# A change to a kernel

A Trainium2 kernel in Tile. Each change is traced through the code before it is run; then its result is given, and at the end why.

## The inputs

From the reference program:

~~~python
D_MODEL = 1024
BATCH = 1
SEQ = 1024
DEPTH = 1
N_META = 16
BLOCK_Q = 128
SB_HEADS = 8
SB_HEAD_DIM = 64
SB_WIDTH = SB_HEADS * SB_HEAD_DIM
DSA_HEADS = 8
DSA_HEAD_DIM = 64
DSA_WIDTH = DSA_HEADS * DSA_HEAD_DIM
IDX_HEADS = 8
IDX_DIM = 64
TOPK_MAX = 256
REL_BUCKETS = 32
REL_MAX_DIST = 128
LN_EPS = 1e-5
DEEPNORM_ALPHA = (2.0 * DEPTH) ** 0.25
DEEPNORM_BETA = (8.0 * DEPTH) ** -0.25
COLS = [SB_WIDTH, SB_WIDTH, SB_WIDTH, SB_WIDTH,
        DSA_WIDTH, DSA_HEAD_DIM, DSA_HEAD_DIM, DSA_WIDTH,
        IDX_HEADS * IDX_DIM, IDX_DIM, IDX_HEADS,
        D_MODEL, D_MODEL]
IN_COLS = sum(COLS)
kernel_name = "hybrid_stickbreak_dsa_gated"
_drawn_inputs = setup_inputs
def setup_inputs(seed: int = 0) -> dict:
    key = jax.random.key(seed)
    ks = jax.random.split(key, 16)
    f32 = jnp.float32
    n = lambda k, shape, s: (jax.random.normal(k, shape, f32) * s).astype(f32)
    return {
        "x": n(ks[0], (BATCH, SEQ, D_MODEL), 1.0),
        "meta_tokens": n(ks[1], (N_META, D_MODEL), 1.0),
        "ln_in_g": 1.0 + n(ks[2], (D_MODEL,), 0.02),
        "ln_in_b": n(ks[3], (D_MODEL,), 0.02),
        "rel_bias": n(ks[4], (REL_BUCKETS, DSA_HEADS), 0.5),
        "w_in": n(ks[5], (DEPTH, D_MODEL, IN_COLS), D_MODEL ** -0.5),
        "b_gate": n(ks[6], (DEPTH, 2 * D_MODEL), 0.02),
        "idx_kn_g": 1.0 + n(ks[7], (DEPTH, IDX_DIM), 0.02),
        "idx_kn_b": n(ks[8], (DEPTH, IDX_DIM), 0.02),
        "w_pa": n(ks[9], (DEPTH, SB_WIDTH, D_MODEL), SB_WIDTH ** -0.5 * DEEPNORM_BETA),
        "w_pb": n(ks[10], (DEPTH, DSA_WIDTH, D_MODEL), DSA_WIDTH ** -0.5 * DEEPNORM_BETA),
        "w_o": n(ks[11], (DEPTH, D_MODEL, D_MODEL), D_MODEL ** -0.5 * DEEPNORM_BETA),
        "ln_g": 1.0 + n(ks[12], (DEPTH, D_MODEL), 0.02),
        "ln_b": n(ks[13], (DEPTH, D_MODEL), 0.02),
    }
def setup_inputs(seed=0):
    import zlib
    import numpy as np
    out = dict(_drawn_inputs(seed))
    spreads = {}
    factors = {'meta_tokens': 8.0,
     'ln_in_g': 2.77,
     'ln_in_b': 2.962,
     'rel_bias': 8.0,
     'b_gate': 8.0,
     'idx_kn_g': 8.0,
     'idx_kn_b': 8.0,
     'w_pb': 4.227,
     'ln_g': 2.892,
     'ln_b': 2.747}
    for name, (base, spread) in spreads.items():
        noise = np.random.default_rng([zlib.crc32(name.encode()), seed]).standard_normal(out[name].shape)
        drawn = base * np.exp(spread * noise) if base else spread * noise
        out[name] = __import__('jax').numpy.asarray(drawn.astype(out[name].dtype))
    for name, factor in factors.items():
        out[name] = (out[name] * factor).astype(out[name].dtype)
    return out
~~~

## The kernel

This version passes the check below. Parts that the changes do not touch are left out, as marked.

~~~python
from contextlib import ExitStack
import concourse.bass as bass
import concourse.tile as tile
from concourse import mybir
from concourse._compat import with_exitstack
from concourse.masks import make_identity
F32 = mybir.dt.float32
F32R = mybir.dt.float32r
BF16 = mybir.dt.bfloat16
I32 = mybir.dt.int32
I16 = mybir.dt.int16
U16 = mybir.dt.uint16
AF = mybir.ActivationFunctionType
ALU = mybir.AluOpType
AX = mybir.AxisListType
PSUM = bass.MemoryType.PSUM
DRAM = bass.MemoryType.DRAM
D = 1024
KT = 8
NM = 16
S = 1024
T = S + NM
NB = 8
TOPK = 256
EPS = 1e-5
ALPHA = 2.0 ** 0.25
WI_SCALE = 8 ** -0.5 * 64 ** -0.5
FILL = -3.4028234663852886e38
BIG = 1e30
NBW = 400
NF = 127 + NBW
MM = 1.0 / 2400
TR = 0.107
HA = 0.8
HB = 0.25
HC = 0.2
TK_END = 22
LAT_A = 0.0
LEAD_A = 2
LEAD_B = 2
LAT_B = 0.0
VA1 = 0.95
VB1 = 1.0
SA1 = 0.6
SB1 = 0.6
GATES_A = (1, 2, 2, 1)
GATES_B = (1, 1, 1, 2)
DSA0 = 0.0
Q_A, K_A, V_A, Z_A, Q_B, KV_B, Z_B, QI, KI, GA, GB = 0, 4, 8, 12, 16, 20, 21, 25, 29, 30, 38
N_WT = 46
def w_in_starts():
    st = [128 * i for i in range(25)]
    st += [3200 + 128 * i for i in range(4)]
    st += [3712]
    st += [3784 + 128 * i for i in range(16)]
    return st
def weave(*parts):
    live = [[g, max(total, 1e-6), a, b, 0.0] for g, total, a, b in parts]
    while live:
        p = min(live, key=lambda q: q[2] + (q[3] - q[2]) * q[4] / q[1])
        c = next(p[0], None)
        if c is None:
            live.remove(p)
        else:
            p[4] += c
def spread(total, own, want):
    lo, hi = 0.0, 1e3
    for _ in range(60):
        f = (lo + hi) / 2
        if sum(max(0.0, f * w - o) for o, w in zip(own, want)) < total:
            lo = f
        else:
            hi = f
    return [max(0.0, lo * w - o) for o, w in zip(own, want)]
class Feed:
    def __init__(self, gen):
        self.gen, self.owed = gen, 0.0
    def take(self, amount):
        self.owed += amount
        while self.owed > 1e-9:
            c = next(self.gen, None)
            if c is None:
                return
            self.owed -= c
            yield c
    def rest(self):
        yield from self.gen
def chain(*gens):
    for g in gens:
        yield from g
def run(gen):
    for _ in gen:
        pass
def key_chunks(j):
# ... lines 95 to 99 left out
    for n in parts:
        if n < 256:
            out.append((k0 - (256 - n), 256, 256 - n))
        else:
            out.append((k0, n, 0))
        k0 += n
    return out
def off(j):
    return sum(T - 128 * i for i in range(j))
@with_exitstack
def layer_kernel(ctx: ExitStack, tc: tile.TileContext, x, meta, g_col, b_col, g_row, b_row, rel,
                 w_in, bgate, kn_g, kn_b, w_pa, w_pb, w_o, ln_g, ln_b, onehot, out):
    nc = tc.nc
    cst = ctx.enter_context(tc.tile_pool(name="cst", bufs=1))
    sb = ctx.enter_context(tc.tile_pool(name="sb", bufs=1))
    ps = ctx.enter_context(tc.tile_pool(name="ps", bufs=1, space=PSUM))
    dr = ctx.enter_context(tc.tile_pool(name="dr", bufs=1, space=DRAM))
    A, G, SY = nc.scalar, nc.gpsimd, nc.sync
    BUFS = dict(hT=8, wr=2, wh=3, wl=3, sm=4, sm2=9)
    pools = {}
    def open_pool(name, side="left", **bufs):
        pool = tc.tile_pool(name=name, bufs=1, reuse_waits="tile", side=side)
        p = pool.__enter__()
        for t, n in bufs.items():
            BUFS[t] = n
            pools[t] = p
        return pool, p
    def sbt(shape, dt, tag, name):
        return pools.get(tag, sb).tile(shape, dt, name=name, tag=tag, bufs=BUFS[tag])
    PSB = dict(pj=2, z=2, tr=3, pv=1)
    wk_pool, _ = open_pool("wk", sq=6, A=2, yt=1, gs=1)
    def after(ins, name):
        if name is not None:
            tc.add_manual_dep(ins.ins, name,
                              mybir.DependencyInfo(mybir.DependencyClass.NoSync, mybir.DependencyReason.DATA),
                              reason="program order")
    last_pe = [None]
    def pin(ins):
        after(ins, last_pe[0])
        last_pe[0] = ins.ins.name
    class Vector:
        mode, last = "free", None
        def __getattr__(self, op):
            def call(*args, **kw):
                ins = getattr(nc.vector, op)(*args, **kw)
                if self.mode != "free":
                    after(ins, self.last)
                if self.mode != "behind":
                    self.last = ins.ins.name
                return ins
            return call
    V = Vector()
    def mm(*args, **kw):
        pin(nc.tensor.matmul(*args, **kw))
    def tp(*args):
        pin(nc.tensor.transpose(*args))
    def pst(tag, name):
        return ps.tile([128, 512], F32, name=name, tag=tag, bufs=PSB[tag])
    def f(ap):
        return ap.bitcast(F32)
    ident = cst.tile([128, 128], F32, name="ident")
    make_identity(nc, ident)
    ident_h = cst.tile([128, 128], BF16, name="ident_h")
    V.tensor_copy(ident_h, ident)
    not_before = cst.tile([128, 128], BF16, name="not_before")
    V.memset(not_before, -30000.0)
    G.affine_select(not_before, not_before, [[-1, 128]], ALU.is_ge, 0.0, base=0, channel_multiplier=1)
    gc = cst.tile([128, KT], F32, name="gc")
    bc = cst.tile([128, KT], F32, name="bc")
    bg = cst.tile([128, 16], F32, name="bg")
    kg = cst.tile([128, 1], F32, name="kg")
    kb_ = cst.tile([128, 1], F32, name="kb_")
    tailm = cst.tile([128, 1], F32, name="tailm")
    st_all = cst.tile([128, NB + 1, 2], F32, name="st_all")
    eps = cst.tile([128, 1], F32, name="eps")
    V.memset(eps, EPS)
    def rstd_of(var):
        shape = list(var.shape)
        v, y, w = (sbt(shape, F32, "sm2", "v") for _ in range(3))
        A.activation(y, var, AF.Sqrt, bias=eps)
        V.tensor_scalar(v, var, EPS, None, op0=ALU.add)
        yield 0.3
        V.reciprocal(y, y)
        yield 0.2
        V.tensor_tensor(w, y, y, ALU.mult)
        yield 0.2
        V.tensor_tensor(w, w, v, ALU.mult)
        yield 0.2
        V.tensor_scalar(w, w, -0.5, 1.5, op0=ALU.mult, op1=ALU.add)
        yield 0.2
        V.tensor_tensor(var, y, w, ALU.mult)
        yield 0.2
    def moments(src, n, mv):
        s6 = sbt([128, 2, 6], F32, "sm", "s6")
        for hh in range(2):
            V.bn_stats(s6[:n, hh, :], src[:, 512 * hh:512 * hh + 512])
            yield 0.6
        V.bn_aggr(mv[:n], s6[:n])
        yield 0.1
    hT = [sbt([128, 2, T], F32R, "hT", f"hT{k}") for k in range(KT)]
    w0_pool, _ = open_pool("w0", side="right", wh0=2, wl0=2)
    def load_w(src, x=("", "")):
        out_ = []
        for i in range(2):
            raw = sbt([128, 512], F32, "wr", "wraw")
            SY.dma_start(raw, src[:, 512 * i:512 * i + 512])
            hi = sbt([128, 512], F32R, "wh" + x[i], "whi")
            lo = sbt([128, 512], F32R, "wl" + x[i], "wlo")
            A.activation(hi, raw, AF.Copy)
            G.tensor_tensor(lo, raw, f(hi), ALU.subtract)
            out_.append((hi, lo))
        return out_
    Q_CH = [(0, 0, 512), (1, 512, 512)]
    K_CH = [(0, 0, 348), (1, 348, 346), (2, 694, 346)]
    def projections(items, first=False):
        W, posts = {}, []
        for it, x in zip(items, ("00", ("", "")) if first else ()):
            W[it[0]] = load_w(w_in[it[0]], x)
            yield 0.0
        for i, (wt, chunks, evac, post) in enumerate(items):
            left = [it[0] for it in items[i:]]
            if wt not in W:
                W[wt] = load_w(w_in[wt])
            if len({n_ for n_ in left if n_ in W}) < 2:
                for n_ in left:
                    if n_ not in W:
                        W[n_] = load_w(w_in[n_])
                        break
            for ci, c0, n in chunks:
                p = pst("pj", "pj")
                for k in range(KT):
                    hi, lo = W[wt][k // 4]
                    wk = slice(128 * (k % 4), 128 * (k % 4) + 128)
                    mm(p[:, :n], hi[:, wk], hT[k][:, 0, c0:c0 + n], start=(k == 0), stop=False)
                    mm(p[:, :n], hi[:, wk], hT[k][:, 1, c0:c0 + n], start=False, stop=False)
                    mm(p[:, :n], lo[:, wk], hT[k][:, 0, c0:c0 + n], start=False, stop=(k == KT - 1))
                    yield 3 * n * MM
                    while k >= 2 and posts:
                        c = next(posts[0], None)
                        if c is not None:
                            yield c
                            break
                        posts.pop(0)
                evac(ci, c0, n, p)
            if post:
                posts.append(post())
        for g in posts:
            yield from g
    SQ, SK, VS, SIL = {}, {}, {}, {}
    def q_item(wt, scale, key, chunks=Q_CH):
        def evac(ci, c0, n, p):
            a = sbt([128, 2, 512], F32R, "A", "aq")
            A.activation(a[:, 0], p, AF.Copy, scale=scale)
            V.scalar_tensor_tensor(a[:, 1], p, scale, f(a[:, 0]), op0=ALU.mult, op1=ALU.subtract)
            SQ[key, ci] = []
            for h in range(2):
                t = sbt([128, 2, 512], F32R, "sq", "sq")
                for o in (0, 64):
                    SY.dma_start(f(t[o:o + 64]), f(a[64 * h:64 * h + 64]))
                SQ[key, ci].append(t)
        return wt, chunks, evac, None
    def k_item(wt, key, rows, extra=None, post=None):
        def evac(ci, c0, n, p):
            if ci == 0:
                SK[key] = [sbt([128, T], F32R, "sk", "sk") for _ in rows]
            cs = slice(c0, c0 + n)
            for t, r in zip(SK[key], rows):
                A.activation(t[0:64, cs], p[r:r + 64, :n], AF.Copy)
                V.tensor_tensor(t[64:128, cs], p[r:r + 64, :n], f(t[0:64, cs]), ALU.subtract)
            if extra:
                extra(ci, c0, n, p)
        return wt, K_CH, evac, post
    def v_tiles(vt, rows, dsts, flips):
        ph, pl = [0 if not fl else 64 for fl in flips], [64 if not fl else 0 for fl in flips]
        for t0, nt in ((0, 4), (4, 4)):
            p = pst("tr", "vtr")
            for i in range(nt):
                tp(p[:, 128 * i:128 * i + 128], vt[:, 128 * (t0 + i):128 * (t0 + i) + 128], ident)
            p3 = p.rearrange("p (t d) -> p t d", t=4)
            for r, dst, a, b in zip(rows, dsts, ph, pl):
                A.activation(dst[:, t0:t0 + nt, a:a + 64], p3[:, :, r:r + 64], AF.Copy)
                V.tensor_tensor(dst[:, t0:t0 + nt, b:b + 64], p3[:, :, r:r + 64],
                                f(dst[:, t0:t0 + nt, a:a + 64]), ALU.subtract)
            yield 4 * TR
        p = pst("tr", "vtr")
        tp(p[:, 0:128], vt[:, T - 128:T], ident)
        for r, dst, a, b in zip(rows, dsts, ph, pl):
            A.activation(dst[:, 8, a:a + 64], p[:, r:r + 64], AF.Copy, scale=tailm)
            V.scalar_tensor_tensor(dst[:, 8, b:b + 64], p[:, r:r + 64], tailm, f(dst[:, 8, a:a + 64]),
                                   op0=ALU.mult, op1=ALU.subtract)
        yield TR
    def v_item(m):
        vt = []
        def evac(ci, c0, n, p):
            if ci == 0:
                vt.append(sbt([128, T], F32, "A", "kv"))
            A.activation(vt[0][:, c0:c0 + n], p[:, :n], AF.Copy)
        def post():
            VS[m] = [sbt([128, 9, 128], F32R, "vs", "vs") for _ in range(2)]
            yield from v_tiles(vt[0], (0, 64), VS[m], (False, True))
        return V_A + m, K_CH, evac, post
    def z_item(m):
        def evac(ci, c0, n, p):
            t = sbt([128, 512], F32, "sil", "sil")
            A.activation(t, p, AF.Sigmoid)
            V.tensor_tensor(t, p, t, ALU.mult)
            SIL[m, ci] = t
        return Z_A + m, Q_CH, evac, None
    g_d = dr.tile([16, 128, S], F32, name="g_d")
    n_gates = [0]
    def gate_item():
        n_ = n_gates[0]
        n_gates[0] += 1
        def evac(ci, c0, n, p):
            t = sbt([128, 512], F32, "gs", "gs")
            A.activation(t, p, AF.Identity, bias=bg[:, n_:n_ + 1])
            SY.dma_start(g_d[n_][:, c0:c0 + n], t)
        return GA + n_, Q_CH, evac, None
    def qk(j, c0, n, q2, sk, mask=None):
        p = pst("z", "z")
        qs = slice(128 * (j % 4), 128 * (j % 4) + 128)
        mm(p[:, :n], q2[:, 0, qs], sk[:, c0:c0 + n], start=True, stop=False)
        if mask is not None:
            mm(p[:, mask:mask + 128], ident_h, not_before, start=False, stop=False)
        mm(p[:, :n], q2[:, 1, qs], sk[:, c0:c0 + n], start=False, stop=True)
        return p
    def qk_cost(j):
        return sum(2 * n * MM for _, n, _ in key_chunks(j))
    VST = []
    vtb = []
    def kv_evac(ci, c0, n, p):
        if ci == 0:
            vtb.append(sbt([128, T], F32, "A", "vtb"))
            V.memset(vtb[0][0:64], 0.0)
        A.activation(vtb[0][64:128, c0:c0 + n], p[64:128, :n], AF.Copy)
    def kv_post():
        VST.append(sbt([128, 9, 128], F32R, "vs", "vst"))
        yield from v_tiles(vtb[0], (64,), (VST[0],), (False,))
    ki = {}
    wsc = cst.tile([128, NB, 8], F32, name="wsc")
    m9 = cst.tile([128, 9], F32, name="m9")
    v9 = cst.tile([128, 9], F32, name="v9")
    def ki_evac(ci, c0, n, p):
        if ci == 0:
            ki["t"] = sbt([128, T], F32, "A", "kv")
        A.activation(ki["t"][:, c0:c0 + n], p[:, :n], AF.Copy)
    def ki_norm():
        kt, kn = ki["t"], kip.tile([128, 9, 72], F32, name="kn")
        V.memset(kn[:, 8, :], 0.0)
        for t0, nt in ((0, 4), (4, 4)):
            p = pst("tr", "ktr")
            for i in range(nt):
                tp(p[:, 128 * i:128 * i + 128], kt[:, 128 * (t0 + i):128 * (t0 + i) + 128], ident)
            A.activation(kn[:, t0:t0 + nt, :], p.rearrange("p (t d) -> p t d", t=4)[:, :, 0:72], AF.Copy)
        p = pst("tr", "ktr")
        tp(p[:NM, 0:128], kt[:, S:T], ident)
        A.activation(kn[:NM, 8, :], p[:NM, 0:72], AF.Copy)
        yield 9 * TR
        V.tensor_scalar(wsc, kn[:, 0:NB, 64:72], WI_SCALE, None, op0=ALU.mult)
        kx = kip.tile([128, 9, 64], F32, name="kx")
        kq = kip.tile([128, 9, 64], F32, name="kq")
        V.tensor_reduce(m9, kn[:, :, 0:64], AX.X, ALU.add)
        V.tensor_scalar(m9, m9, 1.0 / 64, None, op0=ALU.mult)
        V.tensor_tensor(kx, kn[:, :, 0:64], m9[:, :, None].to_broadcast([128, 9, 64]), ALU.subtract)
        V.tensor_tensor(kq, kx, kx, ALU.mult)
        V.tensor_reduce(v9, kq, AX.X, ALU.add)
        V.tensor_scalar(v9, v9, 1.0 / 64, None, op0=ALU.mult)
        run(rstd_of(v9))
        ki["k2"] = kip.tile([128, 9, 2, 64], F32, name="k2")
        for i in range(2):
            V.tensor_tensor(ki["k2"][:, :, i, :], kx, v9[:, :, None].to_broadcast([128, 9, 64]), ALU.mult)
    def ki_stack():
        k2 = ki["k2"]
        kf = kip.tile([128, T], F32, name="kf")
        for t0, nt in ((0, 4), (4, 4), (8, 1)):
            p = pst("tr", "ktr")
            for i in range(nt):
                w = NM if t0 + i == 8 else 128
                tp(p[:, 128 * i:128 * i + w], k2[:w, t0 + i].rearrange("p a d -> p (a d)"), ident[:w, :w])
            w = NM if t0 == 8 else 512
            A.activation(kf[:, 128 * t0:128 * t0 + w], p[:, :w], AF.Identity, scale=kg, bias=kb_)
        kh = kip.tile([128, T], F32R, name="kh")
        V.tensor_copy(kh, kf)
        V.tensor_copy(ski[0:64], kf[0:64])
        V.tensor_tensor(ski[64:128], kf[64:128], f(kh[64:128]), ALU.subtract)
        yield 9 * TR
    Q0, Q1 = [Q_CH[0]], [Q_CH[1]]
    todo = [q_item(QI, 1.0, "i0", Q0), (KI, K_CH, ki_evac, ki_norm), q_item(QI, 1.0, "i0", Q1)]
    g0 = gate_item()
    todo += [(g0[0], Q0, g0[2], ki_stack), (g0[0], Q1, g0[2], None)]
    todo += [q_item(QI + 1, 1.0, "i1"), q_item(QI + 2, 1.0, "i2"), q_item(QI + 3, 1.0, "i3")]
    def qkv(m):
        return [q_item(Q_A + m, 0.125, f"a{m}"), k_item(K_A + m, m, (0, 64)), v_item(m)]
    todo += qkv(0)
    for m in range(4):
        todo += [gate_item(), z_item(m)]
        if m < 3:
            todo += qkv(m + 1)
        else:
            todo += [q_item(Q_B, 0.125, "b0"), k_item(KV_B, "b", (0,), kv_evac, kv_post)]
        todo += [gate_item() for _ in range(GATES_A[m])]
    for m in range(4):
        if m < 3:
            todo += [q_item(Q_B + m + 1, 0.125, f"b{m + 1}")]
        todo += [gate_item() for _ in range(GATES_B[m])]
    assert n_gates[0] == 16
    pj = Feed(projections(todo, True))
    ln_pool, lnp = open_pool("ln", c=9, hf=4)
    xs = [sbt([128, D], F32, "c", "xt") for _ in range(NB)]
    mt = sbt([NM, D], F32, "c", "mt")
    mst = lnp.tile([128, 1, 2], F32, name="mst")
    def load_x(u, parts=1):
        for c0 in range(0, D, D // parts):
            SY.dma_start(xs[u][:, c0:c0 + D // parts], x[128 * u:128 * u + 128, c0:c0 + D // parts])
    def norm(u):
        mean, rstd = st_all[:, u, 0:1], st_all[:, u, 1:2]
        if u % 2:
            nb = sbt([128, 1], F32, "sm2", "nb")
            V.scalar_tensor_tensor(nb, mean, -1.0, rstd, op0=ALU.mult, op1=ALU.mult)
            A.activation(xs[u], xs[u], AF.Identity, scale=rstd, bias=nb)
        else:
            V.tensor_scalar(xs[u], xs[u], mean, rstd, op0=ALU.subtract, op1=ALU.mult)
    def to_hT(half):
        cols = slice(512 * half, 512 * half + 512)
        for k in range(KT):
            p = pst("tr", "xtr")
            for i in range(4):
                tp(p[:, 128 * i:128 * i + 128], xs[4 * half + i][:, 128 * k:128 * k + 128], ident)
            hf = sbt([128, 512], F32, "hf", "hf")
            A.activation(hf, p, AF.Identity, scale=gc[:, k:k + 1], bias=bc[:, k:k + 1])
            V.tensor_copy(hT[k][:, 0, cols], hf)
            (G if k % 2 else V).tensor_tensor(hT[k][:, 1, cols], hf, f(hT[k][:, 0, cols]), ALU.subtract)
            yield 4 * TR
    load_x(0, 2)
    SY.dma_start(gc, g_col)
    SY.dma_start(bc, b_col)
    for u in range(1, 4):
        load_x(u)
    next(pj.gen)
    for u in range(4, 6):
        load_x(u)
    next(pj.gen)
    for u in range(6, 8):
        load_x(u)
    SY.dma_start(mt, meta)
    SY.dma_start(bg, bgate)
    SY.dma_start(kg, kn_g)
    SY.dma_start(kb_, kn_b)
    def x_moments(*us):
        return chain(*[moments(xs[u], 128, st_all[:, u, :]) for u in us])
    def norms(*us):
        for u in us:
            norm(u)
            yield 0.7
    def mt_norm():
        V.memset(mst, 1.0)
        yield from moments(mt, NM, mst[:, 0])
        yield from rstd_of(mst[:, :, 1])
        V.tensor_scalar(mt, mt, mst[:NM, 0, 0:1], mst[:NM, 0, 1:2], op0=ALU.subtract, op1=ALU.mult)
        yield 0.7
    V.mode = "order"
    run(x_moments(0, 1))
    weave((rstd_of(st_all[:, 0:2, 1]), 1.3, 0, 0.6), (x_moments(2, 3), 2.6, 0, 1))
    weave((rstd_of(st_all[:, 2:4, 1]), 1.3, 0, 1), (norms(0, 1), 1.4, 0, 1))
    run(norms(2, 3))
    half = 512 * 24 * MM
    weave((to_hT(0), 32 * TR, 0, HA), (pj.take(half), half, HB, 1), (x_moments(4, 5, 6, 7), 5.2, HC, 1))
    weave((rstd_of(st_all[:, 4:8, 1]), 1.3, 0, 1))
    run(norms(4, 5, 6, 7))
    weave((to_hT(1), 32 * TR, 0, HA), (pj.take(694 * 24 * MM), 694 * 24 * MM, 0, 1), (mt_norm(), 3.3, 0, 1))
    V.memset(tailm, 1.0)
    G.affine_select(tailm, tailm, [[0, 1]], ALU.is_ge, 0.0, base=-112, channel_multiplier=1)
    relt = cst.tile([32, 8], F32, name="relt")
    oh = lnp.tile([32, NF], F32, name="oh")
    fd = dr.tile([128, 8, NF], F32, name="fd")
    rb = lnp.tile([8, NF], F32, name="rb")
    fd0 = dr.tile([8, NF], F32, name="fd0")
    def meta_hT():
        p = pst("tr", "mtr")
        for k in range(KT):
            tp(p[:, 16 * k:16 * k + 16], mt[:, 128 * k:128 * k + 128], ident[:NM, :NM])
        hm = lnp.tile([128, KT, NM], F32, name="hm")
        V.tensor_tensor(hm, p[:, 0:128].rearrange("p (k t) -> p k t", k=KT),
                        gc[:, :, None].to_broadcast([128, KT, NM]), ALU.mult)
        V.tensor_tensor(hm, hm, bc[:, :, None].to_broadcast([128, KT, NM]), ALU.add)
        for k in range(KT):
            G.tensor_copy(hT[k][:, 0, S:T], hm[:, k])
            G.tensor_tensor(hT[k][:, 1, S:T], hm[:, k], f(hT[k][:, 0, S:T]), ALU.subtract)
        yield 8 * TR
    run(meta_hT())
    V.mode = "free"
    SY.dma_start(relt, rel)
    SY.dma_start(oh, onehot)
    for c0, n in ((0, 512), (512, NF - 512)):
        p = pst("tr", "rbp")
        mm(p[:8, :n], relt, oh[:, c0:c0 + n], start=True, stop=True)
        A.activation(rb[:, c0:c0 + n], p[:8, :n], AF.Copy)
    SY.dma_start(fd0, rb)
    SY.dma_start(fd, fd0[None, :, :].to_broadcast([128, 8, NF]))
    ln_pool.__exit__(None, None, None)
    att_pool, attp = open_pool("att", scr=1)
    mk_all = attp.tile([128, off(NB)], BF16, name="mk_all")
    idx_pool, idxp = open_pool("idx", r=3)
    ski = idxp.tile([128, T], F32R, name="ski")
    sc = idxp.tile([128, off(NB)], F32, name="sc")
    sc_d = dr.tile([128, off(NB)], F32, name="sc_d")
    ki_pool, kip = open_pool("ki")
    run(pj.take((346 + 512 * 3) * 24 * MM + 18 * TR))
    ki_pool.__exit__(None, None, None)
    w0_pool.__exit__(None, None, None)
    kv_pool, _ = open_pool("kv", side="right", sk=3, vs=3)
    def score_of(j):
        return sc[:, off(j):off(j) + T - 128 * j]
    first = [True] * NB
    def idx_scores(m, c):
        for h in range(2):
            for j in range(4 * c, 4 * c + 4):
                s = score_of(j)
                w = wsc[:, j, 2 * m + h:2 * m + h + 1]
                for c0, n, sk in key_chunks(j):
                    z = qk(j, c0, n, SQ[f"i{m}", c][h], ski)
                    r = sbt([128, 512], F32, "r", "r")
                    A.activation(r[:, :n - sk], z[:, sk:n], AF.Relu)
                    o = c0 + sk - 128 * j
                    d = s[:, o:o + n - sk]
                    if first[j]:
                        V.tensor_scalar(d, r[:, :n - sk], w, 0.0, op0=ALU.mult, op1=ALU.add)
                    else:
                        V.scalar_tensor_tensor(d, r[:, :n - sk], w, d, op0=ALU.mult, op1=ALU.add)
                    yield 2 * n * MM
                first[j] = False
    fill = (512 * 8 + 1040 / 2) * 24 * MM
    weave((chain(*[idx_scores(m, c) for m in range(4) for c in range(2)]), 8 * sum(map(qk_cost, range(NB))), 0, 1),
          (pj.take(fill), fill, 0, 1))
    NK = NB - 1
    SM = [128, NK]
    cnt = cst.tile(SM, F32, name="cnt")
    hit = cst.tile(SM, F32, name="hit")
    sgn = cst.tile(SM, F32, name="sgn")
    ofs = cst.tile(SM, F32, name="ofs")
    lofs = cst.tile(SM, F32, name="lofs")
    need = cst.tile(SM, F32, name="need")
    cand = cst.tile(SM, F32, name="cand")
    top = cst.tile(SM, F32, name="top")
    rowm = cst.tile(SM, I32, name="rowm")
    thr = cst.tile(SM, I32, name="thr")
    thl = cst.tile(SM, I32, name="thl")
    xk = mk_all.bitcast(I16)
    yk = mk_all.bitcast(U16)
    def span(j):
        return slice(off(j), off(j) + T - 128 * j)
    def width(j):
        return T - 128 * j
    def count(src, col, j):
        scr = sbt([128, T], BF16, "scr", "scr")
        V.tensor_scalar(scr[:, :width(j)], src, col[:, j:j + 1], 0.0, op0=ALU.is_ge, op1=ALU.add,
                        accum_out=cnt[:, j:j + 1])
    zero7 = cst.tile(SM, F32, name="zero7")
# ... lines 558 to 575 left out
    def step(keys, b):
        for j in range(NK):
            count(keys[:, span(j)], cand, j)
            yield 1
        V.tensor_tensor(hit, cnt, need, ALU.is_ge)
        V.scalar_tensor_tensor(cand, hit, float(1 << b), cand, op0=ALU.mult, op1=ALU.add)
        V.tensor_scalar(cand, cand, -(2.0 ** (b - 1) if b else 1.0), None, op0=ALU.add)
    def low_halves():
        V.tensor_copy(top, cand)
# ... lines 585 to 599 left out
    def causal_mask(s):
        G.affine_select(s[:, 0:128], s[:, 0:128], [[1, 128]], ALU.is_ge, -BIG, base=0, channel_multiplier=-1)
# ... lines 602 to 620 left out
    def topk():
# ... lines 622 to 624 left out
        for b in range(15, -1, -1):
            yield from step(yk, b)
        V.tensor_copy(thr, top)
        V.tensor_copy(thl, cand)
# ... lines 629 to 633 left out
        for j in range(NK - 1, -1, -1):
            yield from select(j)
    TOPK_OPS = 33 * NK + 3 * NK
    def behind(gen):
        while True:
            V.mode = "behind"
            c = next(gen, None)
            V.mode = "free"
            if c is None:
                return
            yield c
    tk = Feed(behind(topk()))
    stk_pool, stkp = open_pool("stk", at=3, atl=3, ba=1, bb=1, sil=2, ys=2, se=1, c0=1, c1=1, c2=1, c3=1)
    ya_d = dr.tile([4, 128, S], F32, name="ya_d")
    at0 = stkp.tile([128, 3, 128], F32R, name="at0")
    V.tensor_scalar(at0[:, 2], ident, 0.0, None, op0=ALU.mult)
    CT = {}
    def stick_scores(m, h, pr):
        w0 = T - 256 * pr
        ct = CT[m, h, pr] = sbt([128, 2 * w0 - 128], F32, f"c{pr}", "ct")
        for bi in range(2):
            j, cb, w = 2 * pr + bi, bi * w0, w0 - 128 * bi
            bt = sbt([128, T - 128 * bi], F32, "bb" if bi else "ba", "bt")
            for ci, (c0, n, s) in enumerate(key_chunks(j)):
                z = qk(j, c0, n, SQ[f"a{m}", pr // 2][h], SK[m][h], s if ci == 0 else None)
                o = c0 + s - 128 * j
                A.activation(bt[:, o:o + n - s], z[:, s:n], AF.Sigmoid, scale=-1.0)
                A.activation(ct[:, cb + o:cb + o + n - s], z[:, s:n], AF.Sigmoid)
                yield 2 * n * MM
            V.tensor_tensor_scan(bt[:, :w], bt[:, :w], bt[:, :w], 1.0, ALU.mult, ALU.min)
            G.tensor_tensor(ct[:, cb + 1:cb + w], ct[:, cb + 1:cb + w], bt[:, :w - 1], ALU.mult)
    def evac_at(p, n):
        hi = sbt([128, 512], F32R, "at", "athi")
        lo = sbt([128, 512], F32R, "atl", "atlo")
        A.activation(hi[:, :n], p[:, :n], AF.Copy)
        V.tensor_tensor(lo[:, :n], p[:, :n], f(hi[:, :n]), ALU.subtract)
        return hi, lo
    def weigh(pv, groups, lat, lead):
        todo = []
        for i in range(len(groups) + lead + 1):
            if i < len(groups):
                c, hl = groups[i]()
                todo.append(hl)
                yield c + (lat if i == 1 else 0)
            for d in range(2):
                g = i - lead - d
                if not 0 <= g < len(groups):
                    continue
                for n_, (v, a) in enumerate(todo[g][d]):
                    mm(pv[:, 0:256], v, a, start=(g, d, n_) == (0, 0, 0),
                       stop=(d == 1 and g == len(groups) - 1 and n_ == len(todo[g][d]) - 1))
                yield len(todo[g][d]) * TR
    YS = {}
    def stick_values(m, h, pr):
        j0, w0, c = 2 * pr, T - 256 * pr, pr // 2
        ct, v = CT.pop((m, h, pr)), VS[m][h]
        slots = list(range(j0 + 1, 9))
        pv = pst("pv", "pv")
        def turn(s0):
            p = pst("tr", "atr")
            for i in range(2):
                kt_ = slots[s0 + i]
                ka = T - 128 if kt_ == 8 else 128 * kt_
                for bi in range(2):
                    o = bi * w0 + ka - 128 * (j0 + bi)
                    tp(p[:, 256 * i + 128 * bi:256 * i + 128 * bi + 128], ct[:, o:o + 128], ident)
            return evac_at(p, 512)
        def first():
            p = pst("tr", "atr")
            tp(p[:, 0:128], ct[:, 0:128], ident)
            A.activation(at0[:, 0], p[:, 0:128], AF.Copy)
            V.tensor_tensor(at0[:, 1], p[:, 0:128], f(at0[:, 0]), ALU.subtract)
            az = [bass.AP(tensor=at0.tensor, offset=at0.offset + 128 * i, ap=[[384, 128], [128 * (2 - i), 2], [1, 128]])
                  for i in range(2)]
            return TR, [[(v[:, j0, :], az[i])] for i in range(2)]
        def rest(s0):
            hl = turn(s0)
            return 4 * TR, [[(v[:, slots[s0 + i], :], t[:, 256 * i:256 * i + 256]) for i in range(2)] for t in hl]
        yield from weigh(pv, [first] + [lambda s0=s0: rest(s0) for s0 in range(0, len(slots), 2)], LAT_A, LEAD_A)
        if (m, c) not in YS:
            YS[m, c] = sbt([128, 512], F32, "ys", "ys")
        yc = YS[m, c][:, 256 * (pr % 2):256 * (pr % 2) + 256]
        a, b = 64 * h, 64 - 64 * h
        t = sbt([128, 256], F32, "yt", "yt")
        A.activation(t[a:a + 64], pv[b:b + 64, 0:256], AF.Copy)
        V.tensor_tensor(yc[a:a + 64], pv[a:a + 64, 0:256], t[a:a + 64], ALU.add)
        if h == 1:
            G.tensor_tensor(yc, yc, SIL[m, c][:, 256 * (pr % 2):256 * (pr % 2) + 256], ALU.mult)
            SY.dma_start(ya_d[m][:, 256 * pr:256 * pr + 256], yc)
    def stick_cost(pr):
        return sum(qk_cost(2 * pr + i) for i in range(2)), TR * (4 + 8 * (8 - 2 * pr))
    units = [(m, h, pr) for m in range(4) for h in range(2) for pr in range(4)]
    run(pj.take(1040 * 36 * MM))
    fill = 1040 * 24 * MM + 9 * TR
    weave((stick_scores(*units[0]), stick_cost(0)[0], 0, 0.6), (pj.take(fill), fill, 0, 1))
    def stick_busy(i):
        a, b = units[i][2], units[(i + 1) % len(units)][2]
        return 0.6 * (4 - a) + 0.5 + 2.08 * (T - 256 * b - 64) / 1000 + 2.0
    spare = [max(0.5, 12.0 - stick_busy(i)) for i in range(TK_END)] + [0.0] * (len(units) - TK_END)
    for i, u in enumerate(units):
        rows = 1024 * (3 + GATES_A[u[0]]) + (2080 if u[0] < 3 else 1040)
        total = (rows * 24 * MM + 9 * TR) + 2 * sum(sum(stick_cost(pr)) for pr in range(4))
        vc = stick_cost(u[2])[1]
        parts = [(stick_values(*u), vc + LAT_A, 0, VA1)]
        sc_ = 0
        if i + 1 < len(units):
            sc_ = stick_cost(units[i + 1][2])[0]
            parts.insert(0, (stick_scores(*units[i + 1]), sc_, 0, SA1))
        fill = max(0.0, total / 8 - vc - sc_)
        n_tk = (TOPK_OPS + 1) * spare[i] / sum(spare)
        weave(*parts, (pj.take(fill), fill, 0, 1), (tk.take(n_tk), n_tk, 0, 1))
    run(tk.rest())
    stk_pool.__exit__(None, None, None)
    dsa_pool, dsap = open_pool("dsa", at=3, atl=3, c=4, nbt=2, mb=4, mx=6, yb=1)
    yb_d = dr.tile([4, 128, S], F32, name="yb_d")
    LT, NBT, YB = {}, {}, {}
    def dsa_scores(m, j):
# ... lines 751 to 759 left out
        L = []
        for h in range(2):
            lt = sbt([128, T], F32, "c", "lt")
            for ci, (c0, n, s) in enumerate(chunks):
                z = qk(j, c0, n, SQ[f"b{m}", j // 4][h], SK["b"][0])
                o = c0 + s - 128 * j
                cost, n = 2 * n * MM, n - s
                if ci == 0:
                    mb = sbt([128, NBW], F32, "mb", "mb")
                    G.tensor_tensor(mb[:, :n], mk[:, :n], NBT[m][:, h, :n], ALU.add)
                    add, init = mb[:, :n], 3e38
                else:
                    add, init = mk[:, o:o + n], mxs[:, h, ci - 1:ci]
                V.tensor_tensor_reduce(lt[:, o:o + n], z[:, s:s + n], add, -1.0, init, ALU.add, ALU.min,
                                       mxs[:, h, ci:ci + 1])
                yield cost
            A.activation(lt[:, :w], lt[:, :w], AF.Exp, scale=-1.0, bias=mxs[:, h, len(chunks) - 1:len(chunks)],
                         accum_out=sm[:, h:h + 1])
            L.append(lt)
        V.reciprocal(sm, sm)
        LT[m, j] = L, sm
    def dsa_values(m, j):
        L, sm = LT.pop((m, j))
        slots = list(range(j, 9))
        pairs = [slots[i:i + 2] for i in range(0, len(slots), 2)]
        pv = pst("pv", "pv")
        def turn(sl):
            p = pst("tr", "ptr")
            for i, kt_ in enumerate(sl):
                o = (T - 128 if kt_ == 8 else 128 * kt_) - 128 * j
                for h in range(2):
                    tp(p[:, 256 * i + 128 * h:256 * i + 128 * h + 128], L[h][:, o:o + 128], ident)
            return evac_at(p, 256 * len(sl))
        def group(sl):
            hl = turn(sl)
            return 2 * TR * len(sl), [[(VST[0][:, kt_, :], t[:, 256 * i:256 * i + 256]) for i, kt_ in enumerate(sl)]
                                      for t in hl]
        yield from weigh(pv, [lambda sl=sl: group(sl) for sl in pairs], LAT_B, LEAD_B)
        for h in range(2):
            mm(pv[64 * h:64 * h + 64, 256:384], sm[:, h:h + 1].to_broadcast([128, 64]), ident, start=True, stop=True)
        yield 4 * TR
        if m not in YB:
            YB[m] = sbt([128, S], F32, "yb", "ybt")
# ... lines 803 to 810 left out
    def dsa_cost(j):
        return 2 * qk_cost(j), TR * (4 * (9 - j) + 4)
    units = [(m, j) for m in range(4) for j in range(NB - 1, -1, -1)]
    AHEAD = 1
    for u in units[:AHEAD]:
        weave((dsa_scores(*u), 1, 0, 1))
    def dsa_busy(j, nxt):
        return 0.65 * (9 - j) / 2 + 0.7 + sum(2 * (0.12 + n / 960) for _, n, _ in key_chunks(nxt)) + DSA0
    for i, u in enumerate(units):
        if u[1] == NB - 1:
            order = list(range(NB - 1, -1, -1)) + [NB - 1]
# ... lines 822 to 837 left out
    tl_pool, _ = open_pool("tl", gt=5, wh1=1, wl1=1, wo=4, rw=2, x0=1)
    zb_pool, _ = open_pool("zb", side="right", yb_=4)
    ya_pool, _ = open_pool("yap", ya_=4)
    yah, ybh = [], []
    def load_ya(m):
        t = sbt([128, 2, S], F32R, "ya_", "ya")
        for c in range(2):
            cs = slice(512 * c, 512 * c + 512)
            yr = sbt([128, 512], F32, "gt", "yr")
            SY.dma_start(yr, ya_d[m][:, cs])
            A.activation(t[:, 0, cs], yr, AF.Copy)
            V.tensor_tensor(t[:, 1, cs], yr, f(t[:, 0, cs]), ALU.subtract)
        yah.append(t)
# ... lines 851 to 866 left out
    run(projections([zb_item(m) for m in range(4)]))
    def branch(w, i, yh, c, tag):
        p = pst(tag, "br")
        cs = slice(512 * c, 512 * c + 512)
        hi, lo = w[i]
        for k in range(4):
            wk = slice(128 * k, 128 * k + 128)
            mm(p, hi[:, wk], yh[k][:, 0, cs], start=(k == 0), stop=False)
            mm(p, hi[:, wk], yh[k][:, 1, cs], start=False, stop=False)
            mm(p, lo[:, wk], yh[k][:, 0, cs], start=False, stop=(k == 3))
        return p
    def load_gate(n_, c):
        t = sbt([128, 512], F32, "gt", "gt")
        SY.dma_start(t, g_d[n_][:, 512 * c:512 * c + 512])
        A.activation(t, t, AF.Sigmoid)
        return t
    def load_wo(k, tag):
        t = sbt([128, 2, S], F32R, tag, "wo")
        for h_ in range(2):
            ws = slice(512 * h_, 512 * h_ + 512)
            raw = sbt([128, 512], F32, "wr" if k in (0, 1, 2, 3, 7) else "gt", "wraw")
            SY.dma_start(raw, w_o[k][:, ws])
            A.activation(t[:, 0, ws], raw, AF.Copy)
            V.tensor_tensor(t[:, 1, ws], raw, f(t[:, 0, ws]), ALU.subtract)
        return t
    def row_bc(src, tag, name):
        t = sbt([128, D], F32, tag, name)
        SY.dma_start(t, bass.AP(tensor=src.tensor, offset=src.offset, ap=[[0, 128], [1, D]]))
        return t
    agr = row_bc(g_row, "rw", "agr")
    abr = row_bc(b_row, "rw", "abr")
    def residual(u, tag):
        xr = sbt([128, D], F32, tag, "xr")
        SY.dma_start(xr, x[128 * u:128 * u + 128, :])
        E = G if u % 2 else V
        V.tensor_scalar(xr, xr, st_all[:, u, 0:1], st_all[:, u, 1:2], op0=ALU.subtract, op1=ALU.mult)
        E.tensor_tensor(xr, xr, agr, ALU.mult)
        E.tensor_tensor(xr, xr, abr, ALU.add)
        return xr
# ... lines 906 to 908 left out
    AH = 1
# ... lines 910 to 931 left out
    wo_pool, _ = open_pool("wo2", wo_=4)
# ... lines 933 to 935 left out
    end_pool, _ = open_pool("end", side="right", rows=2, xr=4)
# ... lines 937 to 939 left out
    def out_part(u, c0, n, p, ks):
        us = slice(128 * u, 128 * u + 128)
        cs = slice(c0, c0 + n)
        for k in ks:
            mm(p[:, :n], M[k][:, 0, us], wo[k][:, 0, cs], start=(k == 0), stop=False)
            mm(p[:, :n], M[k][:, 0, us], wo[k][:, 1, cs], start=False, stop=False)
            mm(p[:, :n], M[k][:, 1, us], wo[k][:, 0, cs], start=False, stop=(k == KT - 1))
# ... lines 947 to 950 left out
        for ci, (c0, n) in enumerate(cuts):
# ... lines 952 to 978 left out
def _arrays(inputs):
# ... lines 980 to 982 left out
    wt = np.stack([w[:, s:s + 128].reshape(KT, 128, 128).transpose(1, 0, 2).reshape(128, 1024)
                   for s in w_in_starts()])
    def br(v):
        v = v[0].reshape(4, 128, 4, 2, 128)
        return v.transpose(2, 1, 3, 0, 4).reshape(4, 128, 1024)
# ... lines 988 to 997 left out
    return {
# ... lines 999 to 1002 left out
        "kn_g": np.tile(a["idx_kn_g"][0], 2).reshape(128, 1), "kn_b": np.tile(a["idx_kn_b"][0], 2).reshape(128, 1),
# ... lines 1004 to 1006 left out
def kernel(**inputs):
# ... lines 1008 to 1012 left out
    for name, v in _arrays(inputs).items():
        v = np.ascontiguousarray(v)
        arrays[f"in_{name}_dram"] = v
        args.append(nc.dram_tensor(f"in_{name}_dram", v.shape, mybir.dt.from_np(v.dtype), kind="ExternalInput").ap())
    args.append(nc.dram_tensor("out_0_dram", (S, D), F32, kind="ExternalOutput").ap())
# ... lines 1018 to 1022 left out
~~~

## The check

Each version is built for the chip and then run in the instruction-level simulator with its race detector on. The run must end, and the outputs must be finite and agree with the reference within bounds. A version can fail by a data race, a semaphore race, a deadlock, NaN or inf, wrong values, a read of memory that it has not written, or a refusal by the build. The simulator fills memory that was never written with NaN and refuses most reads of bytes that still belong to an earlier tile. Tile gives a tile its slot at its first write; tiles of one tag take their slots in the order in which the code first writes them, while other ready work may be reordered; a deadlock over slots is found when the kernel is built. The race detector takes semaphore waits and drains, with what follows from them, as order. Queue order serves between TensorE's matmuls and transposes, except in the row-tile case below; on another engine it does not order a compute instruction's write after an earlier compute instruction's read, whatever the distance. It also counts as data races, when nothing orders them, two engines on one PSUM bank and 32-partition quadrant, reads included; two matmuls from different row tiles of one tiling mode into one bank and quadrant; and two Pool instructions in which different Q7 cores both read or both write the same 16 partitions, the cores being counted from each operand's start partition. A wait on an engine's compute instruction covers its earlier compute instructions. Most reads of SBUF or PSUM bytes last written under another tensor's name are refused, padding included.

## Change 1, to the kernel above

~~~diff
--- before.py
+++ after.py
@@ -31,20 +31,24 @@
 NF = 127 + NBW
 MM = 1.0 / 2400
 TR = 0.107
-HA = 0.8
-HB = 0.25
+HA = 0.3
+HB = 0.15
 HC = 0.2
+HD = 0.6
+HE = 1.0
+HF = 0.8
+HG = 0.6
 TK_END = 22
 LAT_A = 0.0
 LEAD_A = 2
 LEAD_B = 2
 LAT_B = 0.0
-VA1 = 0.95
+VA1 = 0.7
 VB1 = 1.0
 SA1 = 0.6
 SB1 = 0.6
-GATES_A = (1, 2, 2, 1)
-GATES_B = (1, 1, 1, 2)
+GATES_A = (1, 1, 1, 1)
+GATES_B = (1, 1, 1, 3)
 DSA0 = 0.0
 Q_A, K_A, V_A, Z_A, Q_B, KV_B, Z_B, QI, KI, GA, GB = 0, 4, 8, 12, 16, 20, 21, 25, 29, 30, 38
 N_WT = 46
@@ -197,7 +201,7 @@
         V.bn_aggr(mv[:n], s6[:n])
         yield 0.1
     hT = [sbt([128, 2, T], F32R, "hT", f"hT{k}") for k in range(KT)]
-    w0_pool, _ = open_pool("w0", side="right", wh0=2, wl0=2)
+    w0_pool, _ = open_pool("w0", side="right", wh0=6, wl0=6)
     def load_w(src, x=("", "")):
         out_ = []
         for i in range(2):
@@ -211,10 +215,18 @@
         return out_
     Q_CH = [(0, 0, 512), (1, 512, 512)]
     K_CH = [(0, 0, 348), (1, 348, 346), (2, 694, 346)]
+    def product(w, p, o, c0, n):
+        for k in range(KT):
+            hi, lo = w[k // 4]
+            wk = slice(128 * (k % 4), 128 * (k % 4) + 128)
+            mm(p[:, o:o + n], hi[:, wk], hT[k][:, 0, c0:c0 + n], start=(k == 0), stop=False)
+            mm(p[:, o:o + n], hi[:, wk], hT[k][:, 1, c0:c0 + n], start=False, stop=False)
+            mm(p[:, o:o + n], lo[:, wk], hT[k][:, 0, c0:c0 + n], start=False, stop=(k == KT - 1))
+            yield 3 * n * MM
     def projections(items, first=False):
         W, posts = {}, []
-        for it, x in zip(items, ("00", ("", "")) if first else ()):
-            W[it[0]] = load_w(w_in[it[0]], x)
+        if first:
+            W[items[0][0]] = load_w(w_in[items[0][0]])
             yield 0.0
         for i, (wt, chunks, evac, post) in enumerate(items):
             left = [it[0] for it in items[i:]]
@@ -227,13 +239,8 @@
                         break
             for ci, c0, n in chunks:
                 p = pst("pj", "pj")
-                for k in range(KT):
-                    hi, lo = W[wt][k // 4]
-                    wk = slice(128 * (k % 4), 128 * (k % 4) + 128)
-                    mm(p[:, :n], hi[:, wk], hT[k][:, 0, c0:c0 + n], start=(k == 0), stop=False)
-                    mm(p[:, :n], hi[:, wk], hT[k][:, 1, c0:c0 + n], start=False, stop=False)
-                    mm(p[:, :n], lo[:, wk], hT[k][:, 0, c0:c0 + n], start=False, stop=(k == KT - 1))
-                    yield 3 * n * MM
+                for k, cost in enumerate(product(W[wt], p, 0, c0, n)):
+                    yield cost
                     while k >= 2 and posts:
                         c = next(posts[0], None)
                         if c is not None:
@@ -384,9 +391,9 @@
         V.tensor_tensor(ski[64:128], kf[64:128], f(kh[64:128]), ALU.subtract)
         yield 9 * TR
     Q0, Q1 = [Q_CH[0]], [Q_CH[1]]
-    todo = [q_item(QI, 1.0, "i0", Q0), (KI, K_CH, ki_evac, ki_norm), q_item(QI, 1.0, "i0", Q1)]
-    g0 = gate_item()
-    todo += [(g0[0], Q0, g0[2], ki_stack), (g0[0], Q1, g0[2], None)]
+    start = [q_item(QI, 1.0, "i0"), (KI, K_CH, ki_evac, None), gate_item()]
+    g1 = gate_item()
+    todo = [(g1[0], Q0, g1[2], ki_stack), (g1[0], Q1, g1[2], None)]
     todo += [q_item(QI + 1, 1.0, "i1"), q_item(QI + 2, 1.0, "i2"), q_item(QI + 3, 1.0, "i3")]
     def qkv(m):
         return [q_item(Q_A + m, 0.125, f"a{m}"), k_item(K_A + m, m, (0, 64)), v_item(m)]
@@ -419,32 +426,34 @@
             A.activation(xs[u], xs[u], AF.Identity, scale=rstd, bias=nb)
         else:
             V.tensor_scalar(xs[u], xs[u], mean, rstd, op0=ALU.subtract, op1=ALU.mult)
-    def to_hT(half):
-        cols = slice(512 * half, 512 * half + 512)
+    def to_hT(u0, nu):
+        cols = slice(128 * u0, 128 * (u0 + nu))
         for k in range(KT):
-            p = pst("tr", "xtr")
-            for i in range(4):
-                tp(p[:, 128 * i:128 * i + 128], xs[4 * half + i][:, 128 * k:128 * k + 128], ident)
-            hf = sbt([128, 512], F32, "hf", "hf")
-            A.activation(hf, p, AF.Identity, scale=gc[:, k:k + 1], bias=bc[:, k:k + 1])
+            if nu == 4 or k % 2 == 0:
+                p, o = pst("tr", "xtr"), 0
+            else:
+                o = 256
+            for i in range(nu):
+                tp(p[:, o + 128 * i:o + 128 * i + 128], xs[u0 + i][:, 128 * k:128 * k + 128], ident)
+            hf = sbt([128, 128 * nu], F32, "hf", "hf")
+            A.activation(hf, p[:, o:o + 128 * nu], AF.Identity, scale=gc[:, k:k + 1], bias=bc[:, k:k + 1])
             V.tensor_copy(hT[k][:, 0, cols], hf)
             (G if k % 2 else V).tensor_tensor(hT[k][:, 1, cols], hf, f(hT[k][:, 0, cols]), ALU.subtract)
-            yield 4 * TR
+            yield nu * TR
     load_x(0, 2)
+    load_x(1)
     SY.dma_start(gc, g_col)
     SY.dma_start(bc, b_col)
-    for u in range(1, 4):
+    for u in range(2, 4):
         load_x(u)
-    next(pj.gen)
-    for u in range(4, 6):
-        load_x(u)
-    next(pj.gen)
-    for u in range(6, 8):
+    W0 = [load_w(w_in[it[0]], "00") for it in start]
+    for u in range(4, 8):
         load_x(u)
     SY.dma_start(mt, meta)
     SY.dma_start(bg, bgate)
     SY.dma_start(kg, kn_g)
     SY.dma_start(kb_, kn_b)
+    next(pj.gen)
     def x_moments(*us):
         return chain(*[moments(xs[u], 128, st_all[:, u, :]) for u in us])
     def norms(*us):
@@ -458,15 +467,21 @@
         V.tensor_scalar(mt, mt, mst[:NM, 0, 0:1], mst[:NM, 0, 1:2], op0=ALU.subtract, op1=ALU.mult)
         yield 0.7
     V.mode = "order"
+    P0 = [pst(tag, "pj") for tag in ("pj", "z", "pj")]
+    def first_part(i):
+        for it, w, p in zip(start, W0, P0):
+            yield from product(w, p, 256 * i, 256 * i, 256)
+            if i == 1:
+                it[2](0, 0, 512, p)
+    qt = 256 * 24 * MM
     run(x_moments(0, 1))
-    weave((rstd_of(st_all[:, 0:2, 1]), 1.3, 0, 0.6), (x_moments(2, 3), 2.6, 0, 1))
-    weave((rstd_of(st_all[:, 2:4, 1]), 1.3, 0, 1), (norms(0, 1), 1.4, 0, 1))
-    run(norms(2, 3))
-    half = 512 * 24 * MM
-    weave((to_hT(0), 32 * TR, 0, HA), (pj.take(half), half, HB, 1), (x_moments(4, 5, 6, 7), 5.2, HC, 1))
-    weave((rstd_of(st_all[:, 4:8, 1]), 1.3, 0, 1))
-    run(norms(4, 5, 6, 7))
-    weave((to_hT(1), 32 * TR, 0, HA), (pj.take(694 * 24 * MM), 694 * 24 * MM, 0, 1), (mt_norm(), 3.3, 0, 1))
+    weave((rstd_of(st_all[:, 0:2, 1]), 1.3, 0, 1), (x_moments(2), 1.3, 0, 1))
+    weave((norms(0, 1), 1.4, 0, 0.5), (chain(x_moments(3), rstd_of(st_all[:, 2:4, 1])), 2.6, 0, 1))
+    weave((to_hT(0, 2), 16 * TR, 0, HA), (first_part(0), 3 * qt, HB, 1), (to_hT(2, 2), 16 * TR, HD, HE),
+          (chain(norms(2, 3), x_moments(4, 5), rstd_of(st_all[:, 4:6, 1])), 5.3, HC, 1))
+    weave((first_part(1), 3 * qt, 0, 1), (to_hT(4, 4), 32 * TR, HF, 1),
+          (chain(norms(4, 5), x_moments(6, 7), rstd_of(st_all[:, 6:8, 1]), norms(6, 7)), 6.7, 0, HG),
+          (mt_norm(), 3.3, HG, 1))
     V.memset(tailm, 1.0)
     G.affine_select(tailm, tailm, [[0, 1]], ALU.is_ge, 0.0, base=-112, channel_multiplier=1)
     relt = cst.tile([32, 8], F32, name="relt")
@@ -504,7 +519,19 @@
     sc = idxp.tile([128, off(NB)], F32, name="sc")
     sc_d = dr.tile([128, off(NB)], F32, name="sc_d")
     ki_pool, kip = open_pool("ki")
-    run(pj.take((346 + 512 * 3) * 24 * MM + 18 * TR))
+    def second_part(i):
+        p = pst("pj", "pj")
+        yield from product(W0[i], p, 0, 512, 512)
+        start[i][2](1, 512, 512, p)
+    def ki_rest():
+        for c0, n in ((512, 256), (768, 272)):
+            p = pst("z", "pj")
+            yield from product(W0[1], p, 0, c0, n)
+            ki_evac(1, c0, n, p)
+    run(second_part(0))
+    run(ki_rest())
+    weave((ki_norm(), 9 * TR, 0.2, 1), (second_part(2), 2 * qt, 0, 1))
+    run(pj.take(1024 * 24 * MM + 9 * TR))
     ki_pool.__exit__(None, None, None)
     w0_pool.__exit__(None, None, None)
     kv_pool, _ = open_pool("kv", side="right", sk=3, vs=3)
@@ -721,7 +748,7 @@
             G.tensor_tensor(yc, yc, SIL[m, c][:, 256 * (pr % 2):256 * (pr % 2) + 256], ALU.mult)
             SY.dma_start(ya_d[m][:, 256 * pr:256 * pr + 256], yc)
     def stick_cost(pr):
-        return sum(qk_cost(2 * pr + i) for i in range(2)), TR * (4 + 8 * (8 - 2 * pr))
+        return sum(qk_cost(2 * pr + i) for i in range(2)), TR * (3 + 4 * (8 - 2 * pr))
     units = [(m, h, pr) for m in range(4) for h in range(2) for pr in range(4)]
     run(pj.take(1040 * 36 * MM))
     fill = 1040 * 24 * MM + 9 * TR
~~~

### Trace

1. The diff in order.
   - Constants: weave windows HA to HG, VA1 0.7, GATES_A and GATES_B.
   - `w0` pool: tags `wh0`, `wl0` go from 2 to 6 slots.
   - `product` takes the matmul loop out of `projections` with a PSUM offset `o`; the `first` branch loads one weight with the default tags.
   - `todo`: the first three items move to `start`; `g1` carries `ki_stack`.
   - `to_hT(u0, nu)`: with nu=2, two k share one `tr` bank; `hf` tiles have 256 or 512 columns.
   - Load order: `W0` holds six hi/lo pairs.
   - `P0` takes two `pj` banks and one `z` bank; `first_part`, new weaves.
   - `second_part`, `ki_rest`, `ki_norm` run explicitly.
   - `stick_cost` becomes 3+4*(8-2pr).

2. Gate count. `start` takes 1, `g1` 1, the loop 4, GATES_A 4, GATES_B 6: 16, so the assert holds. `g_d` rows and `bg` columns stay 0 to 15.

3. Does SBUF still hold it? At the `ki` phase:
   - `sb`: hT 66560, wr/wh/wl 16384, sm and sm2 about 832.
   - `wk`: 24576+8320+1024+2048=35968. `cst`: about 2176 printed.
   - `att`: 2080+9472. `idx`: 6144+4160+18944. `ki`: 2592+2304+2304+4608+4160+4160=20128.
   - `w0`: 12×2048=24576.

   The sum is about 207424 of roughly 212992 bytes, about 5.4 KiB to spare, and hidden `cst` tiles could eat into it. The later `stk` phase, unchanged and passing, carries the same base: 121920−2176+2176, att 11552, kv 26304, at/atl 12288, ba/bb 7808, sil/ys 8192, c0 to c3 18944, at0 1536, which is 208544 without `se` and even if `idx` has been closed. It exceeds the new phase on the same base, so the new phase fits. The `ln` phase (about 50 KiB instead of 60) is smaller.

4. Weight slots. `load_w(..., "00")` gives tags `wh0` and `wl0`; three items × 2 = 6 tiles, each in its own slot until `w0_pool.__exit__`. Last readers are `second_part(0)`, `ki_rest` and `second_part(2)`, all emitted before that exit. `next(pj.gen)` then loads GA+1 into `wh`, two of three slots. At item 0 one weight is held, so QI+1 loads; its second tile waits for the first g1 tile, released by g1's matmuls, which need nothing of QI+1. No cycle.

5. Is `hT` read before it is written in emission order? Third weave: `to_hT(0,2)` step n sits at 0.0375n; `first_part(0)` step m at 0.15+0.0354m and reads hT[m%8]. At m=0, steps n≤4 are out; at m=4, n≤7; at m=7 all eight. Always n≥m, so each reader follows its writer. `to_hT(2,2)` starts at 0.6; norm 3 is at 0.2+0.8×0.7/5.3=0.31, earlier. `rstd_of(st_all[:, 2:4, 1])` ended in the weave before. Columns 256 to 511 are complete before the last weave, where `first_part(1)` reads them.

6. Last weave: chain cost 1.4+2.6+1.3+1.4=6.7 ends by 0.6, so xs[4..7] are normalised before `to_hT(4,4)` at 0.8. Statistics 4 and 5 come from the weave before. `mt_norm` finishes inside this weave and `meta_hT` follows. Ordered.

7. PSUM accumulation in `P0`. Columns 0:256 form a complete group in `first_part(0)`; `first_part(1)` starts a group at 256 in the same bank. Does its start flag damage the first half? The Trainium skill's PSUM page says a first matmul clears written bits over the bank, not data, and the first group adds nothing afterwards. Within one bank the groups never interleave, since each `product` call writes its own bank and the halves run one after the other. The evac then reads 512 written columns.

8. `to_hT` with nu=2: odd k transposes into columns 256:512 of the bank that ScalarE reads at 0:256. Is that a bank collision? It is one tile, and Tile serialises two engines on one bank of a tensor, so the transposes wait for the read. Each `hf` column read is written by the activation; slots take the largest shape.

9. Slots with pinned queues. PE is chained, VectorE is in "order" mode. `pj`: P0[0], P0[2], then `second_part(0)` waits for the q evac, emitted earlier. `z`: P0[1], then the two `ki_rest` tiles. `A`: aq, kv, then the second aq takes the first aq's slot after its DMAs. `sm2`: at most 3+1+3 of 9. Every release is emitted before the tile that needs it.

10. Key item. `ki_evac(0,0,512)` allocates `ki["t"]`; `ki_rest` adds 512:768 and 768:1040 (272 columns) with ci=1. All 1040 columns are written before `ki_norm` transposes them, and `kip` is open by then. `ki_stack` runs as a post during g1's second chunk, at k=2, after `ki_norm` ended. `pj.take(1024*24*MM+9*TR)` pays for exactly two chunks and that post, so `kip` use ends before the pool closes. The feed stands where it stood before (g1's last evac pending), and the `idx_scores` fill of 512*8+520 rows meets the same next items: QI+1..3, Q_A, half of K_A.

11. Stick pacing. Real cost: first group TR plus two matmuls, then 4TR per slot: 3+4*(8-2pr), so the new formula is exact. With GATES_A=1, total/8≈11.31; fills 6.37, 7.65, 8.84, 8.51, repeated; none is clipped. Before the last unit 54.2 has been spent, while K of m+1 ends by 41.1 and V by 51.5, so SK and SQ exist when `stick_scores(m+1,0,0)` is emitted, and the v post finishes in the last unit.
   - `sk`: k evac at about 24 is in the fourth unit; SK[m][0] was last read in the third. Free.
   - `sq`: the second chunk at 20.3 falls at 0.71 of the third unit, after the scores ending at 0.6.
   - `vs`: VS[m][0] is finished after the fourth unit.
   - `sil`: z(m+1) evacuates after unit 8m+7.

   For m=3 the fills are 5.07, 6.35, 7.54, 7.21, but 8.83 in the last unit, which has no next scores; b1's first chunk, near 47, is in the last unit, after the a3 tiles it needs are released.

12. GATES_B (1,1,1,3) feeds the DSA pacing lines, which are left out, as is the line that drains the rest; nothing printed contradicts them.

13. Weighing. Riskiest access: `first_part(0)` reading hT[k] while `to_hT(0,2)` is still being emitted; the windows 0–0.3 and 0.15–1 keep the writer ahead, and PE order plus tracked dependencies cover the run. Next is the space in step 3, bounded by the `stk` phase. Sums keep their k order, so values should match. The forecast is a pass; residual doubt lies in the unseen DSA pacing.

Verdict before the run: it passes the check (chance of passing: 87 in 100).

### Result

The version passed the check.

## Why change 1 passed

A near version read memory that it had not written, or went out of bounds:

~~~text
RuntimeError: Attempt to read data for sbuf tensor st_all_85 (id: 15) accessed memory that's partially uninitialized
~~~

From that version to this one:

~~~diff
--- before.py
+++ after.py
@@ -32,6 +32,6 @@
 MM = 1.0 / 2400
 TR = 0.107
-HA = 0.8
-HB = 0.25
+HA = 0.3
+HB = 0.15
 HC = 0.2
 HD = 0.6
@@ -477,5 +477,5 @@
     run(x_moments(0, 1))
     weave((rstd_of(st_all[:, 0:2, 1]), 1.3, 0, 1), (x_moments(2), 1.3, 0, 1))
-    weave((norms(0, 1), 1.4, 0, 1), (x_moments(3), 1.3, 0, 1), (rstd_of(st_all[:, 2:4, 1]), 1.3, 0.5, 1))
+    weave((norms(0, 1), 1.4, 0, 0.5), (chain(x_moments(3), rstd_of(st_all[:, 2:4, 1])), 2.6, 0, 1))
     weave((to_hT(0, 2), 16 * TR, 0, HA), (first_part(0), 3 * qt, HB, 1), (to_hT(2, 2), 16 * TR, HD, HE),
           (chain(norms(2, 3), x_moments(4, 5), rstd_of(st_all[:, 4:6, 1])), 5.3, HC, 1))
~~~

The message concerns the order of block 3's statistics. `bn_aggr` writes `st_all[:, 3, :]` through `mv[:n]`; `rstd_of(st_all[:, 2:4, 1])` reads its variance at once with `A.activation(y, var, AF.Sqrt, bias=eps)` and `V.tensor_scalar(v, var, EPS, ...)`. The passing line is `chain(x_moments(3), rstd_of(st_all[:, 2:4, 1]))`: `chain` finishes the first generator before it starts the second, so the `bn_aggr` is emitted first whatever the weights, and the tracked dependency then orders the run.

The near version gave the two generators separate windows. `x_moments(3)` costs 0.6, 0.6, 0.1 in 1.3 over 0 to 1, so its steps start at 0, about 0.46 and about 0.92; `bn_aggr` is the third. `rstd_of` began at 0.5, before that write. Block 2 was written and block 3 was not, which fits "partially uninitialized" on `st_all_85`. The message does not name the instruction; the `Sqrt` or the `tensor_scalar` beside it is the likely reader. The other two lines of the diff, `HA` and `HB`, mend a second order that this message does not report: with 0.8 and 0.25, `first_part(0)` would read `hT[4]` at 0.375, before `to_hT(0, 2)` writes it at 0.4.

The deciding rule comes from the message and the code: a read of a tile that the simulator checks must follow, in emission order, the write of every byte it covers.

On a chip. No chip run of this version is shown, and a pass in the simulator leaves that open.

The trace in hindsight. The outcome was forecast correctly, but no step examines the line that decides it. Step 5 says the `rstd_of(st_all[:, 2:4, 1])` "ended in the weave before", which is true, without asking whether it follows block 3's `bn_aggr` there. Step 13 names `first_part(0)` reading hT as riskiest; its recount holds (0.0375n against 0.15+0.0354m).

Step 1: "the first three items move" is incomplete: the first gate's two entries move to `start` as well, so five `todo` entries over three weights go there.

Step 9: "VectorE is in "order" mode" holds only up to `run(meta_hT())`; `second_part` and `ki_rest` are emitted after `V.mode = "free"`.

Step 11: "K of m+1 ends by 41.1 and V by 51.5" counts a gate that was fed before the first unit. By the step's own 20.3 for Q, K ends near 30.7 and V near 41.1, and the v post ends near 45.3, in the sixth unit and not in the last. What it concludes for SK and SQ still holds.

Step 12 rested on left-out pacing lines, and step 3 left a doubt about hidden `cst` tiles; the passing build settles the space doubt, and the run the DSA pacing doubt. These recounted numbers agree: 207424 and 208544 bytes on the printed tiles, 16 gates, stick fills from 6.37.

To carry over. When a change reweights interleaved instruction generators, place each reader's first step against the step that writes its operand, and check whether a chain or only window numbers keeps the writer first.
